# A change to a kernel

A Trainium2 kernel in raw Bass for eight cores. Each change is traced through the code before it is run; then its result is given, and at the end why.

## The inputs

From the reference program:

~~~python
D_MODEL = 1024
BATCH = 1
SEQ = 512
DEPTH = 2
CHUNK = 64
SC_WIDTH = D_MODEL // 2
SC_KERNEL = 3
GLA_HEADS = 4
GLA_DK = D_MODEL // 2 // GLA_HEADS
GLA_DV = D_MODEL // GLA_HEADS
GLA_RANK = 16
GLA_GATE_NORM = 16.0
CF_KERNEL = 31
MLP_HIDDEN = 4 * D_MODEL
EPS = 1e-6
GLA_KEY = GLA_HEADS * GLA_DK
GLA_VAL = GLA_HEADS * GLA_DV
AB_SPLIT = (SC_WIDTH, SC_WIDTH, SC_WIDTH, GLA_KEY, GLA_KEY, GLA_VAL, GLA_VAL, GLA_RANK)
AB_IN = sum(AB_SPLIT)
AB_MIX = SC_WIDTH + GLA_VAL
kernel_name = "hybrid_shortconv_gla_conformer_trunk"
_drawn_inputs = setup_inputs
def setup_inputs(seed: int = 0) -> dict:
    key = jax.random.key(seed)
    ks = iter(jax.random.split(key, 32))
    ne = (DEPTH + 1) // 2
    no = DEPTH // 2
    D = D_MODEL
    def nrm(shape, scale):
        return jax.random.normal(next(ks), shape, jnp.float32) * scale
    def gain(shape):
        return 1.0 + nrm(shape, 0.02)
    return {
        "x": nrm((BATCH, SEQ, D), 1.0),
        "norm_mix_pre": gain((DEPTH, D)),
        "norm_mix_post": gain((DEPTH, D)),
        "norm_mlp_pre": gain((DEPTH, D)),
        "norm_mlp_post": gain((DEPTH, D)),
        "ab_w_in": nrm((ne, D, AB_IN), D ** -0.5),
        "gla_w_gk2": nrm((ne, GLA_RANK, GLA_KEY), GLA_RANK ** -0.5),
        "gla_b_gk2": nrm((ne, GLA_KEY), 0.01),
        "sc_w_conv": nrm((ne, SC_KERNEL, SC_WIDTH), SC_KERNEL ** -0.5),
        "gla_norm_g": gain((ne, GLA_DV)),
        "ab_w_out": nrm((ne, AB_MIX, D), AB_MIX ** -0.5),
        "cf_w_pw1": nrm((no, D, 2 * D), D ** -0.5),
        "cf_b_pw1": nrm((no, 2 * D), 0.01),
        "cf_w_dw": nrm((no, CF_KERNEL, D), CF_KERNEL ** -0.5),
        "cf_b_dw": nrm((no, D), 0.01),
        "cf_ln_g": gain((no, D)),
        "cf_ln_b": nrm((no, D), 0.01),
        "cf_w_pw2": nrm((no, D, D), D ** -0.5),
        "cf_b_pw2": nrm((no, D), 0.01),
        "mlp_w1": nrm((DEPTH, D, MLP_HIDDEN), D ** -0.5),
        "mlp_w2": nrm((DEPTH, MLP_HIDDEN, D), MLP_HIDDEN ** -0.5),
    }
def setup_inputs(seed=0):
    import zlib
    import numpy as np
    out = dict(_drawn_inputs(seed))
    spreads = {}
    factors = {'norm_mix_post': 2.914,
     'norm_mlp_pre': 3.347,
     'norm_mlp_post': 10.866,
     'gla_b_gk2': 8.0,
     'gla_norm_g': 5.177,
     'cf_b_pw1': 8.0,
     'cf_b_dw': 5.486,
     'cf_ln_g': 24.762,
     'cf_ln_b': 49.831,
     'cf_b_pw2': 35.471}
    for name, (base, spread) in spreads.items():
        noise = np.random.default_rng([zlib.crc32(name.encode()), seed]).standard_normal(out[name].shape)
        drawn = base * np.exp(spread * noise) if base else spread * noise
        out[name] = __import__('jax').numpy.asarray(drawn.astype(out[name].dtype))
    for name, factor in factors.items():
        out[name] = (out[name] * factor).astype(out[name].dtype)
    return out
~~~

## The kernel

This version passes the check below. Parts that the changes do not touch are left out, as marked.

~~~python
from contextlib import ExitStack
import concourse.bass as bass
import numpy as np
from concourse import mybir
NCORES = 8
P = 128
D = 1024
SEQ = 512
KT = D // P
OWN = SEQ // NCORES
W = P
TILES = SEQ // P
WIN = TILES - 1
HEADS = 4
DK = D // 2 // HEADS
DV = D // HEADS
RANK = 16
QUAD = 32
RANK_ROWS = 2 * QUAD + RANK
KEY = HEADS * DK
SCW = D // 2
GATE_NORM = 16.0
CF_K = 31
HALO = CF_K - 1
CONV_IN = OWN + HALO
HID = 4 * D
HT = HID // P
EPS = 1e-6
LEVELS = 7
HALF = P // 2
CK = 4
CN = 512
CHUNK = CK * CN
STAGES = [("in_proj", 18), ("out_proj", 6), ("up0", 16), ("down0", 16), ("pw1", 8), ("pw2", 4), ("up1", 16), ("down1", 16)]
FIRST, _at = {}, 0
for _name, _n in STAGES:
    FIRST[_name] = _at
    _at += _n
CHUNKS = _at
RAW = 7
LATE_SLOTS = {20: RAW, 21: RAW + 1, 27: RAW + 2, FIRST["pw2"] + RAW + 3: RAW + 3, FIRST["pw2"] + RAW + 4: RAW + 4}
LATE_KB = (16, 24, 32, 44, 52)
SPLIT = 4
AHEAD = SPLIT - 1
def _slots():
    order, held, out = [(s, None) for s in range(RAW)], {}, []
    for i in range(CHUNKS):
        slot, before = (LATE_SLOTS[i], None) if i in LATE_SLOTS else order.pop(0)
        order.append((slot, i))
        held[slot] = held.get(slot, 0) + 1
        out.append((slot, held[slot], before))
    return out
SLOTS = _slots()
POOL_TAPS = 12
def pool_cols(i):
    if FIRST["pw2"] <= i < FIRST["pw2"] + 2:
        return 1792
    return 1024 if i < FIRST["up1"] else 896 if i < FIRST["down1"] else 768
GROUPS = ["k", "q", "sc_x", "sc_c", "sc_b", "v0", "v1", "gate0", "gate1"]
GROUP_COL = {"sc_x": 0, "sc_b": SCW, "sc_c": 2 * SCW, "q": 3 * SCW, "k": 3 * SCW + KEY,
             "v0": 3 * SCW + 2 * KEY, "v1": 3 * SCW + 2 * KEY + CN,
             "gate0": 3 * SCW + 2 * KEY + D, "gate1": 3 * SCW + 2 * KEY + D + CN}
LR_COL = 3 * SCW + 2 * KEY + 2 * D
GROUP_BANK = {"q": 7, "sc_x": 1, "sc_c": 2, "sc_b": 3, "v0": 0, "v1": 1, "gate0": 0, "gate1": 1}
VEC_SIZES = [("mix_pre", 2 * KT), ("mix_post", 2 * KT), ("mlp_pre", 2 * KT), ("mlp_post", 2 * KT),
# ... lines 66 to 71 left out
NVEC = _at
def build(nc, stream, x_t, x_tok, w_lr_in, w_gk2, b_gk2, vecs, squares, masks, halo_valid, b_pw2_rows, out_t):
    fp32, f32r, u8 = mybir.dt.float32, mybir.dt.float32r, mybir.dt.uint8
    ALU, ACT = mybir.AluOpType, mybir.ActivationFunctionType
    ctx = ExitStack()
    with ctx:
        def sb(name, shape, dt=fp32):
            return ctx.enter_context(nc.sbuf_tensor(name, shape, dt))
        def sem(name):
            return ctx.enter_context(nc.semaphore(name))
        raw, w_lo = [], []
        for i in range(RAW):
            with nc.sbuf_tensor(f"w_lo{i}", [P, CHUNK], f32r) as low_part:
                w_lo.append(low_part)
            raw.append(sb(f"raw{i}", [P, CHUNK]))
        w_hi = [sb(f"w_hi{i}", [P, CHUNK], f32r) for i in range(SPLIT)]
        x = sb("x", [P, KT, W])
        vec = sb("vec", [P, NVEC])
        sq_const = sb("sq_const", [P, 6 * P])
# ... lines 91 to 94 left out
        ss_o = sb("ss_o", [P, HEADS])
        ss_end = sb("ss_end", [P, 2])
        r_end = sb("r_end", [P, 1])
        arena_kb = 106
        def place(name, kb, shape, dt=fp32):
            with ExitStack() as below:
                if kb:
                    below.enter_context(nc.sbuf_tensor(name + "_below", [P, kb * 256], fp32))
                return below.enter_context(nc.sbuf_tensor(name, shape, dt))
        xk = place("xk", 0, [P, TILES - 1, D])
        xk_win = place("xk_win", 76, [P, D])
        hx_lo = place("hx_lo", 12, [P, TILES, KT, P], f32r)
        hx_hi = place("hx_hi", 28, [P, TILES, KT, P], f32r)
# ... lines 108 to 144 left out
        mix_lo = place("mix_lo", 6, [P, 12, P], f32r)
        mid_hi = place("mid_hi", 44, [P, HT, P], f32r)
        mid_lo = place("mid_lo", 60, [P, HT, P], f32r)
        mid_own = mid_lo
        y = place("y", 76, [P, D])
        sq = place("sq", 80, [P, KT, P])
        end_junk = place("end_junk", 84, [P, CN])
        b_rows = place("b_rows", 96, [P, D])
        z_tok = place("z_tok", 88, [P, 2, CN])
        z_sq = place("z_sq", 92, [P, 2, CN])
# ... lines 155 to 157 left out
        r_all = place("r_all", 10, [P, OWN])
        sel_r = place("sel_r", 86, [P, P])
        sq_sum = place("sq_sum", 87, [P, W])
        act_d = place("act_d", 11, [P, KT, OWN])
        a_hl = place("a_hl", 0, [P, KT, P], f32r)
        for i in range(len(LATE_SLOTS)):
            w_lo.append(place(f"w_lo{RAW + i}", LATE_KB[i], [P, CHUNK], f32r))
            raw.append(place(f"raw{RAW + i}", LATE_KB[i], [P, CHUNK]))
        prod = [place(f"prod{i}", 44 + 16 * i, [P, 2, CF_K * OWN]) for i in range(2)]
        prod_last = [place("prod_last_v", 76, [P, 2, (CF_K - POOL_TAPS) * OWN]), place("prod_last_p", 100, [P, 2, POOL_TAPS * OWN])]
        ctx.enter_context(nc.sbuf_tensor("arena", [P, arena_kb * 256], fp32))
        ps = ctx.enter_context(nc.psum_tensor("ps", [P, 8, 512], fp32))
# ... lines 170 to 172 left out
        after = sq_const[:, 3 * P:4 * P]
# ... lines 174 to 176 left out
        def vcol(name, c):
            return vec[:, VEC[name] + c:VEC[name] + c + 1]
        def vcols(name, c, n, m):
            return vec[:, VEC[name] + c:VEC[name] + c + n].rearrange("p (a i) -> p a i", i=1).broadcast_to([P, n, m])
        eps = vcol("eps", 0)
# ... lines 182 to 191 left out
        s_raw = [sem(f"s_raw{i}") for i in range(len(raw))]
# ... lines 193 to 196 left out
        s_used = sem("s_used")
# ... lines 198 to 265 left out
        s_h_hi = sem("s_h_hi")
        s_h_lo = sem("s_h_lo")
# ... lines 268 to 273 left out
        s_z_turned = sem("s_z_turned")
        s_own_relu = sem("s_own_relu")
        s_mid_hi = sem("s_mid_hi")
        s_own_square = sem("s_own_square")
        s_mid_lo = sem("s_mid_lo")
        s_pw1_out = sem("s_pw1_out")
        s_pw1_turned = sem("s_pw1_turned")
# ... lines 281 to 293 left out
        s_ln_bias = sem("s_ln_bias")
# ... lines 295 to 297 left out
        s_ln_rms = sem("s_ln_rms")
        s_ln_scaled = sem("s_ln_scaled")
        s_silu = sem("s_silu")
        s_a_hi = sem("s_a_hi")
        s_a_lo = sem("s_a_lo")
        block = ctx.enter_context(nc.Block())
        UP = (FIRST["up0"], FIRST["up1"])
        DOWN = (FIRST["down0"], FIRST["down1"])
        OUT, PW1, PW2 = FIRST["out_proj"], FIRST["pw1"], FIRST["pw2"]
        ENDS = [dict(last=(OUT + 3, OUT + 5), bank=(2, 3), gain=("mix_post", 0), pre=("mlp_pre", 0), bias=None, n=W),
# ... lines 308 to 310 left out
        def mlp_group(i, lag):
            for layer in range(2):
                g, odd = divmod(i - lag - UP[layer] - 1, 2)
                if not odd and 0 <= g < 8:
                    return layer, g
            return None
        def x_tokens(n):
            return x[:, :, W - n:]
        def squares_of(n):
            return flat(sq[:, :, :])[:, 0:KT * n].rearrange("p (a n) -> p a n", n=n)
        def products_of(g, t0, t1):
            buf, first = prod[g % 2], 0
            if g == 3:
                on_pool = t0 >= CF_K - POOL_TAPS
                buf, first = prod_last[on_pool], on_pool * (CF_K - POOL_TAPS)
            return buf[:, :, (t0 - first) * OWN:(t1 - first) * OWN]
# ... lines 327 to 339 left out
        VE_TAPS = CF_K - POOL_TAPS
        def tap_ranges(g):
            return ((0, VE_TAPS),) if g < 2 else ((0, VE_TAPS // 2), (VE_TAPS // 2, VE_TAPS))
        def parts_done(g):
            return sum(2 * len(tap_ranges(before)) for before in range(g))
        def at_level(lv):
            s = P >> lv
            return s, s // 2, halves(flat(b_t[:, :, :]), s)
        @block.sync
        def _(sp):
            def load(i):
                slot, _, before = SLOTS[i]
                if before is not None:
                    sp.wait_ge(s_used, before + 1)
                elif slot >= RAW + 3:
                    sp.wait_ge(s_tap_sums_ps, 2)
                    sp.wait_ge(s_tap_sums, 4)
                elif slot >= RAW:
                    sp.wait_ge(s_used, GROUPS.index("gate0") * 2)
                    if slot == RAW + 2:
                        sp.wait_ge(s_mix_lo, 5)
                sp.dma_start(raw[slot][:, :], stream[i]).then_inc(s_raw[slot], 16)
                if i == PW1 - RAW:
                    sp.wait_ge(s_b_rows_zero, 1)
                    sp.dma_start(b_rows[0:OWN, :], b_pw2_rows).then_inc(s_b_rows, 16)
            sp.dma_start(vec[:, :], vecs).then_inc(s_vec, 16)
            sp.dma_start(w_lr[:, :, :], w_lr_in).then_inc(s_lr_in, 16)
            for j in range(4):
                sp.dma_start(xt[:, :, 2 * j:2 * j + 2, :], x_t[:, :, 2 * j:2 * j + 2, :]).then_inc(s_xt[j], 16)
                if j == 0:
                    load(0)
            load(1)
            sp.dma_start(wgk2[:, :], w_gk2).then_inc(s_gk_in, 16)
            for t in range(TILES):
                sp.dma_start(xk[:, t, :] if t < WIN else xk_win[:, :], x_tok[t]).then_inc(s_xk[t], 16)
            sp.dma_start(b_gk[:, :], b_gk2).then_inc(s_bgk_in, 16)
            sp.dma_start(sq_const[:, :], squares).then_inc(s_const, 16)
            sp.dma_start(mask_in[:, :], masks).then_inc(s_mask, 16)
            sp.dma_start(valid[:, :], halo_valid).then_inc(s_mask, 16)
            for i in range(2, CHUNKS):
                load(i)
            for half in range(2):
                sp.wait_ge(s_x_new, 3 * KT + 4 * half + 4)
                sp.dma_start(out_t[:, 4 * half:4 * half + 4, :], x[:, 4 * half:4 * half + 4, W - OWN:]).then_inc(s_out, 16)
            sp.wait_ge(s_out, 32)
        @block.gpsimd
        def _(pool):
            X_COPY = GROUPS.index("sc_b") * 2 + 2
            nc.gpsimd.memset(scores[:, :, :], 0.0).then_inc(s_zeroed, 1)
            nc.gpsimd.memset(k_lv[:, :, :], 0.0).then_inc(s_zeroed, 1)
            for i in range(CHUNKS):
                if i == X_COPY:
                    for j in range(4):
                        pool.wait_ge(s_xt[j], 16)
                    nc.gpsimd.tensor_copy(x[:, :, :], xt[:, WIN, :, :]).then_inc(s_x_copied, 1)
                if i == 6:
                    pool.wait_ge(s_gates, 2)
                    nc.gpsimd.tensor_tensor(g_12[:, :], g_tok[:, 1, :], g_tok[:, 2, :], ALU.add).then_inc(s_g_12, 1)
                pool.wait_ge(s_hi, i + 1)
                s = i % SPLIT
                cols = slice(CHUNK - pool_cols(i), CHUNK)
                nc.gpsimd.tensor_tensor(w_lo[SLOTS[i][0]][:, cols], raw[SLOTS[i][0]][:, cols], w_hi[s][:, cols].bitcast(fp32),
                                        ALU.subtract).then_inc(s_lo_p, 1)
                if i == PW1 - 2 * RAW:
                    pool.wait_ge(s_mix_lo, 5)
                    nc.gpsimd.memset(b_rows[:, :], 0.0).then_inc(s_b_rows_zero, 1)
                for g in range(4):
                    if i == (PW1 + 7 if g else PW1 + 5):
                        pool.wait_ge(s_u_masked, g + 1)
                        if g == 2:
                            pool.wait_ge(s_tap_sums, 2)
                        for m in range(2):
                            tap_products(nc.gpsimd, g, m, CF_K - POOL_TAPS, CF_K).then_inc(s_prod_p, 1)
        @block.scalar
        def _(act):
            def split(i):
                if i >= CHUNKS:
                    return
                slot, times, _ = SLOTS[i]
                act.wait_ge(s_raw[slot], 16 * times)
                if i >= SPLIT:
                    act.wait_ge(s_used, i - SPLIT + 1)
                nc.scalar.activation(w_hi[i % SPLIT][:, :], raw[SLOTS[i][0]][:, :], ACT.Copy).then_inc(s_hi, 1)
            act.wait_ge(s_vec, 16)
            for kt in range(KT):
# ... lines 425 to 510 left out
            def softplus(i):
                if i == 1:
                    act.wait_ge(s_gk_abs, TILES)
                    nc.scalar.activation(softp[:, :, :], softp[:, :, :], ACT.Exp, scale=-1.0).then_inc(s_softplus, 1)
                if i == 2:
                    act.wait_ge(s_softplus, 1)
                    for half in range(2):
                        at = slice(2 * half, 2 * half + 2)
                        nc.scalar.activation(softp[:, at, :], softp[:, at, :], ACT.Ln, bias=1.0).then_inc(s_softplus, 1)
            def z_out(i):
                for g in range(4):
                    if i == PW1 + 2 * g + 2:
                        act.wait_ge(s_used, i)
                        act.wait_ge(s_h_rms, 2)
                        if g > 1:
                            act.wait_ge(s_pw1_turned, g - 1)
                        nc.scalar.activation(z_tok[:, g % 2, :], ps[:, (g + 2) % 4, :], ACT.Copy, scale=r_tok[:, :]).then_inc(s_pw1_out, 1)
            def end_sums(i):
                for n, e in enumerate(ENDS):
                    for half in range(2):
                        if i == e["last"][half] + (2, 1)[half]:
                            if e["n"] < W:
                                act.wait_ge(s_fold, 2 * (n - 2) + half + 1)
                                src = ps[:, 4 + half, :]
                            elif half == 0:
                                act.wait_ge(s_y, 2 * n + 1)
                                src = y[:, 0:CN]
                            else:
                                act.wait_ge(s_used, i)
                                src = ps[:, e["bank"][1], :]
                            if n or half:
                                act.wait_ge(s_y_squares, 2 * n + half)
                            nc.scalar.activation(end_junk[:, :], src, ACT.Square, accum_out=ss_end[:, half:half + 1]).then_inc(s_y_squares, 1)
                            act.wait_ge(s_y_squares, 2 * n + half + 1)
                            if half == 0:
                                nc.scalar.activation(ss_end[:, 0:1], ss_end[:, 0:1], ACT.Identity, bias=eps, scale=1.0 / D).then_inc(s_y_half_sum, 1)
                            else:
                                act.wait_ge(s_y_half_sum, n + 1)
                                nc.scalar.activation(r_end[:, :], ss_end[:, 1:2], ACT.Sqrt, bias=ss_end[:, 0:1], scale=1.0 / D).then_inc(s_y_root, 1)
                    if i == e["last"][1] + 3 and e["pre"]:
                        act.wait_ge(s_h_sum_ps, n + 1)
                        nc.scalar.activation(r_tok[:, :], ps[:, 5, 0:1], ACT.Sqrt, bias=eps, scale=1.0 / D).then_inc(s_h_root, 1)
            def end_x(i):
                for n, e in enumerate(ENDS):
                    if i == e["last"][1] + 1 and e["pre"]:
                        for m in range(KT):
                            act.wait_ge(s_x_new, KT * n + m + 1)
                            dst = hx_hi[:, WIN, m, 0:e["n"]]
                            nc.scalar.activation(dst, x_tokens(e["n"])[:, m, :], ACT.Copy, scale=vcol(e["pre"][0], e["pre"][1] + m)).then_inc(s_h_hi, 1)
                        src = x_tokens(e["n"]).rearrange("p a (r n) -> p a r n", r=1).broadcast_to([P, KT, W // e["n"], e["n"]])
                        dst = squares_of(W).rearrange("p a (r n) -> p a r n", n=e["n"])
                        nc.scalar.activation(dst, src, ACT.Square).then_inc(s_h_squares, 1)
            def mlp(i):
                at = mlp_group(i, 2)
                if at:
                    layer, g = at
                    if layer == 0:
                        act.wait_ge(s_z_turned, g + 1)
                        nc.scalar.activation(mid_hi[:, 4 * g:4 * g + 4, :], ps[:, 4 + g % 2, :].rearrange("p (a n) -> p a n", n=P),
                                             ACT.Copy).then_inc(s_mid_hi, 1)
                    else:
                        act.wait_ge(s_own_relu, g + 1)
                        nc.scalar.activation(mid_own[:, 4 * g:4 * g + 4, 0:OWN],
                                             z_sq[:, g % 2, 0:4 * OWN].rearrange("p (a n) -> p a n", n=OWN),
                                             ACT.Square).then_inc(s_mid_hi, 1)
            def conv_gates(i):
                for g in range(4):
                    if i == (PW1 + 2 * g + 3 if g < 3 else PW2):
                        act.wait_ge(s_pw1_turned, g + 1)
                        for m in range(2):
                            if g:
                                act.wait_ge(s_glu, 2 * (g - 1) + m + 1)
                            nc.scalar.activation(sg[:, m, :], ps[:, 4 + g % 2, (2 + m) * CONV_IN:(3 + m) * CONV_IN], ACT.Sigmoid,
                                                 bias=vcol("b_pw1", KT + 2 * g + m)).then_inc(s_glu_gate, 1)
            def conv(i):
                if i == PW2:
# ... lines 587 to 590 left out
                    act.wait_ge(s_var, 1)
                    nc.scalar.activation(r_all[:, 0:OWN], r_all[:, 0:OWN], ACT.Sqrt, bias=eps, scale=1.0 / D).then_inc(s_ln_root, 1)
                    for half in range(2):
                        at = slice(4 * half, 4 * half + 4)
                        act.wait_ge(s_ln_bias, half + 1)
                        nc.scalar.activation(act_d[:, at, :], act_d[:, at, :], ACT.Silu).then_inc(s_silu, 1)
                        act.wait_ge(s_silu, half + 1)
                        nc.scalar.activation(a_hl[:, at, 0:OWN], act_d[:, at, :], ACT.Copy).then_inc(s_a_hi, 1)
                    act.wait_ge(s_ln_bias, 2)
                    nc.scalar.activation(r_all[:, 0:1], r_all[:, 0:1], ACT.Sqrt)
            for i in range(CHUNKS + 2):
                mixer(i)
                end_sums(i)
# ... lines 604 to 611 left out
        @block.vector
        def _(dve):
            def split(i):
                if i >= CHUNKS:
                    return
                dve.wait_ge(s_hi, i + 1)
                s, cols = i % SPLIT, slice(0, CHUNK - pool_cols(i))
                nc.vector.tensor_tensor(w_lo[SLOTS[i][0]][:, cols], raw[SLOTS[i][0]][:, cols], w_hi[s][:, cols].bitcast(fp32),
                                        ALU.subtract).then_inc(s_lo_v, 1)
            dve.wait_ge(s_vec, 16)
            dve.wait_ge(s_lr_in, 16)
# ... lines 623 to 775 left out
            def end_copy(i):
                for n, e in enumerate(ENDS):
                    for half in range(2):
                        if i == e["last"][half] + 1:
                            dve.wait_ge(s_used, i)
                            if n and not half:
                                dve.wait_ge(s_y_turned, 2 * n)
                            src, at = ps[:, e["bank"][half], :], slice(half * CN, (half + 1) * CN)
                            if e["n"] == W and half:
                                dve.wait_ge(s_y_squares, 2 * n + 2)
                            if e["bias"]:
                                dve.wait_ge(s_b_rows, 16)
                                nc.vector.tensor_tensor(y[:, at], src, b_rows[:, at], ALU.add).then_inc(s_y, 1)
                            else:
                                nc.vector.tensor_copy(y[:, at], src).then_inc(s_y, 1)
                    if i == e["last"][1] + 1:
                        dve.wait_ge(s_y_root, n + 1)
                        nc.vector.reciprocal(r_end[:, :], r_end[:, :]).then_inc(s_y_rms, 1)
                        dve.wait_ge(s_y_rms, n + 1)
                        nc.vector.tensor_scalar(sel_r[:, 0:e["n"]], ident if e["n"] == W else fold, r_end[:, :], None, ALU.mult).then_inc(s_sel_r, 1)
                    if i == e["last"][1] + 2 and e["pre"]:
                        dve.wait_ge(s_h_squares, n + 1)
                        nc.vector.tensor_reduce(sq_sum[:, :], squares_of(W).rearrange("p a n -> p n a"),
                                                mybir.AxisListType.X, ALU.add).then_inc(s_x_squares_sum, 1)
                    if i == e["last"][1] + 3 and e["pre"]:
                        dve.wait_ge(s_h_root, n + 1)
                        nc.vector.reciprocal(r_tok[:, :], r_tok[:, :]).then_inc(s_h_rms, 1)
            def end_x(i):
                for n, e in enumerate(ENDS):
                    tok = e["n"]
                    if i == e["last"][1] + 1:
                        if n == 0:
                            dve.wait_ge(s_x_copied, 1)
                        def low(m):
                            gain = vcol(e["pre"][0], e["pre"][1] + m)
                            dve.wait_ge(s_h_hi, KT * n + m + 1)
                            dst = hx_lo[:, 0, m, :] if tok == W else hx_hi[:, WIN, m, OWN:]
                            nc.vector.scalar_tensor_tensor(dst, x_tokens(tok)[:, m, :], gain, hx_hi[:, WIN, m, 0:tok].bitcast(fp32),
                                                           ALU.mult, ALU.subtract).then_inc(s_h_lo, 1)
                        for m in range(KT):
                            dve.wait_ge(s_y_turned, 2 * n + m // 4 + 1)
                            nc.vector.scalar_tensor_tensor(x_tokens(tok)[:, m, :], ps[:, 6 + m // 4, m % 4 * tok:(m % 4 + 1) * tok],
                                                           vcol(e["gain"][0], e["gain"][1] + m), x_tokens(tok)[:, m, :],
                                                           ALU.mult, ALU.add).then_inc(s_x_new, 1)
                            if e["pre"] and m:
                                low(m - 1)
                        if e["pre"]:
                            low(KT - 1)
            def mid_low(i):
                at = mlp_group(i, 2)
                if at:
                    layer, g = at
                    n = 8 * layer + g
                    if layer == 0:
                        dve.wait_ge(s_mid_hi, n + 1)
                        nc.vector.tensor_tensor(mid_lo[:, 4 * g:4 * g + 4, :], ps[:, 4 + g % 2, :].rearrange("p (a n) -> p a n", n=P),
                                                mid_hi[:, 4 * g:4 * g + 4, :].bitcast(fp32), ALU.subtract).then_inc(s_mid_lo, 1)
                    else:
                        rl = z_sq[:, g % 2, 0:4 * OWN]
                        sq_z = z_sq[:, g % 2, 4 * OWN:8 * OWN]
                        dve.wait_ge(s_z_turned, n + 1)
                        nc.vector.tensor_scalar(rl, ps[:, 4 + g % 2, 0:4 * OWN], 0.0, None, ALU.max).then_inc(s_own_relu, 1)
                        dve.wait_ge(s_own_relu, g + 1)
                        nc.vector.tensor_tensor(sq_z, rl, rl, ALU.mult).then_inc(s_own_square, 1)
                        dve.wait_ge(s_own_square, g + 1)
                        dve.wait_ge(s_mid_hi, n + 1)
                        nc.vector.tensor_tensor(mid_own[:, 4 * g:4 * g + 4, OWN:], sq_z.rearrange("p (a n) -> p a n", n=OWN),
                                                mid_own[:, 4 * g:4 * g + 4, 0:OWN].bitcast(fp32), ALU.subtract).then_inc(s_mid_lo, 1)
            def z_out(i):
                at = mlp_group(i, 1)
                if at:
                    layer, g = at
                    n = 8 * layer + g
                    dve.wait_ge(s_used, i)
                    dve.wait_ge(s_h_rms, (1, 3)[layer])
                    if layer == 0:
                        nc.vector.tensor_scalar(z_tok[:, g % 2, :], ps[:, g % 4, :], r_tok[:, :], 0.0, ALU.mult, ALU.max).then_inc(s_z_relu, 1)
                        dve.wait_ge(s_z_relu, n + 1)
                        nc.vector.tensor_tensor(z_sq[:, g % 2, :], z_tok[:, g % 2, :], z_tok[:, g % 2, :], ALU.mult).then_inc(s_z_ready, 1)
                    else:
                        nc.vector.tensor_scalar(z_tok[:, g % 2, :], ps[:, g % 4, :], r_tok[:, :], None, ALU.mult).then_inc(s_z_ready, 1)
            def conv(i):
# ... lines 858 to 892 left out
                if i == PW2:
# ... lines 894 to 900 left out
                        nc.vector.scalar_tensor_tensor(d[:, at, :], mean, -1.0 / D, d[:, at, :], ALU.mult, ALU.add).then_inc(s_centred, 1)
                    dve.wait_ge(s_centred, 2)
                    nc.vector.tensor_tensor(act_d[:, :, :], d[:, :, :], vcols("ln_g", 0, KT, OWN), ALU.mult).then_inc(s_ln_gain, 1)
                    split(PW2)
                    dve.wait_ge(s_var_ps, 1)
                    nc.vector.tensor_reduce(r_all[:, 0:OWN], two(7), mybir.AxisListType.X, ALU.add).then_inc(s_var, 1)
                    dve.wait_ge(s_ln_root, 1)
                    nc.vector.reciprocal(r_all[:, 0:OWN], r_all[:, 0:OWN]).then_inc(s_ln_rms, 1)
                    dve.wait_ge(s_ln_rms, 1)
                    ra = r_all[:, 0:OWN].rearrange("p (a n) -> p a n", a=1).broadcast_to([P, 4, OWN])
                    for half in range(2):
                        at = slice(4 * half, 4 * half + 4)
                        dve.wait_ge(s_ln_gain, 1)
                        nc.vector.tensor_tensor(act_d[:, at, :], act_d[:, at, :], ra, ALU.mult).then_inc(s_ln_scaled, 1)
                        dve.wait_ge(s_ln_scaled, half + 1)
                        nc.vector.tensor_tensor(act_d[:, at, :], act_d[:, at, :], vcols("ln_b", 4 * half, 4, OWN), ALU.add).then_inc(s_ln_bias, 1)
                    for half in range(2):
                        at = slice(4 * half, 4 * half + 4)
                        dve.wait_ge(s_a_hi, half + 1)
                        nc.vector.tensor_tensor(a_hl[:, at, OWN:], act_d[:, at, :], a_hl[:, at, 0:OWN].bitcast(fp32), ALU.subtract).then_inc(s_a_lo, 1)
                    split(PW2 + 1)
                    split(PW2 + 2)
            for i in range(CHUNKS + 2):
                mixer(i)
                end_copy(i)
# ... lines 926 to 934 left out
        def _(pe):
            WARM_START, WARM_END, WARM_NORM = 8, 8, 6
            def keep_warm(n, bank, of=ident):
                for _ in range(n):
                    nc.tensor.matmul(ps[:, bank, 0:P], of, of, start=True, stop=True)
            def wait_chunk(i):
                pe.wait_ge(s_lo_v, i + 1)
                pe.wait_ge(s_lo_p, i + 1)
            def cols(i, a, part, c=0, n=CN):
                return (w_hi[i % SPLIT], w_lo[SLOTS[i][0]])[part][:, a * CN + c:a * CN + c + n]
            def product(out, hi, lo, i, a, start, stop, c=0, n=CN):
                nc.tensor.matmul(out, hi, cols(i, a, 0, c, n), start=start, stop=False)
                nc.tensor.matmul(out, lo, cols(i, a, 0, c, n), start=False, stop=False)
                return nc.tensor.matmul(out, hi, cols(i, a, 1, c, n), start=False, stop=stop)
            def product_own(out, hl, i, a, start, stop):
                nc.tensor.matmul(out, hl, cols(i, a, 0), start=start, stop=False)
                return nc.tensor.matmul(out, hl, cols(i, a, 1), start=False, stop=stop)
            h_hi = lambda kt: hx_hi[:, WIN, kt, :]
            h_lo = lambda kt: hx_lo[:, 0, kt, :]
            def mixer_before(i):
# ... lines 955 to 1072 left out
            def out_proj(i):
                half, k0 = ((0, 0), (1, 0), (0, 4), (0, 8), (1, 4), (1, 8))[i - OUT]
                if k0 == 0:
                    pe.wait_ge(s_mix_lo, 1)
                    pe.wait_ge(s_state, HEADS)
                else:
                    pe.wait_ge(s_mix_lo, 1 + 2 * (k0 // 4))
                for a in range(CK):
                    last = product(ps[:, 2 + half, :], mix_hi[:, k0 + a, :], mix_lo[:, k0 + a, :], i, a,
                                   start=k0 + a == 0, stop=k0 + a == 11)
                return last
            def from_h(i, bank, j, end_no, own):
                for a in range(CK):
                    kt = CK * j + a
                    pe.wait_ge(s_h_lo, KT * end_no + kt + 1)
                    if own:
                        last = product_own(ps[:, bank, :], hx_hi[:, WIN, kt, :], i, a, kt == 0, kt == KT - 1)
                    else:
                        last = product(ps[:, bank, :], h_hi(kt), h_lo(kt), i, a, kt == 0, kt == KT - 1)
                return last
            def up(layer, i):
                g, j = divmod(i - UP[layer], 2)
                if j == 0 and g >= 4:
                    pe.wait_ge(s_z_ready, 8 * layer + g - 3)
                return from_h(i, g % 4, j, 2 * layer, layer == 1)
            def down(layer, i):
                half, c = divmod(i - DOWN[layer], 8)
                if c == 0:
                    pe.wait_ge(s_z_ready, 8 * layer + 5 + half)
                pe.wait_ge(s_mid_lo, 8 * layer + c + 1)
                for a in range(CK):
                    kt = CK * c + a
                    if layer == 0:
                        last = product(ps[:, half, :], mid_hi[:, kt, :], mid_lo[:, kt, :], i, a, kt == 0, kt == HT - 1)
                    else:
                        last = product_own(ps[:, half, :], mid_own[:, kt, :], i, a, kt == 0, kt == HT - 1)
                return last
            def pw1(i):
                g, j = divmod(i - PW1, 2)
                return from_h(i, (g + 2) % 4, j, 1, False)
            def pw2(i):
                half, j = divmod(i - PW2, 2)
                pe.wait_ge(s_a_lo, j + 1)
                pe.wait_ge(s_pw1_out, 4)
                for a in range(CK):
                    kt = CK * j + a
                    last = product_own(ps[:, 2 + half, :], a_hl[:, kt, :], i, a, kt == 0, kt == KT - 1)
                return last
            def mlp_before(i):
                at = mlp_group(i, 2)
                if at:
                    layer, g = at
                    n = 8 * layer + g
                    pe.wait_ge(s_z_ready, n + 1)
                    if g > 1:
                        pe.wait_ge(s_mid_lo, n - 1)
                    for m in range(4):
                        if layer == 0:
                            last = nc.tensor.transpose(ps[:, 4 + g % 2, m * P:(m + 1) * P], z_sq[:, g % 2, m * P:(m + 1) * P], ident)
                        else:
                            last = nc.tensor.matmul(ps[:, 4 + g % 2, m * OWN:(m + 1) * OWN], z_tok[:, g % 2, m * P:(m + 1) * P], fold,
                                                    start=True, stop=True)
                    last.then_inc(s_z_turned, 1)
# ... lines 1136 to 1146 left out
                    def sums(bank, of, c0, c1):
                        for c in range(c0, c1, 2):
                            last = nc.tensor.matmul(ps[:, bank, 0:2 * OWN], ones, flat(of[:, c:c + 2, :]), start=c == 0, stop=c == KT - 2)
                        return last
# ... lines 1151 to 1199 left out
_INS = ["stream", "x_t", "x_tok", "w_lr_in", "w_gk2", "b_gk2", "vecs", "squares", "masks", "halo_valid", "b_pw2_rows"]
def _columns(a):
    return np.ascontiguousarray(a.reshape(-1, P).T)
def _shape_constants():
    j, i = np.arange(P)[:, None], np.arange(P)[None, :]
    squares = np.concatenate([np.ones((P, P)), np.eye(P), (j <= i) / GATE_NORM, (j > i) / GATE_NORM, np.ones((P, P)) / GATE_NORM,
                              np.tile(np.eye(OWN), (P // OWN, P // OWN))], axis=1).astype(np.float32)
    levels = []
    for lv in range(LEVELS):
        s = P >> lv
        n = np.arange(HALF)
        row = (n // (s // 2)) * s + s // 2 + n % (s // 2)
        levels.append((j // s == row // s) & (j % s < s // 2))
    return squares, np.concatenate([*levels, j == i], axis=1).astype(np.float32)
def _chunk(w, k0, c0, n=CN):
    return w[k0 * P:(k0 + CK) * P, c0:c0 + n].reshape(CK, P, n).transpose(1, 0, 2)
def _three(a, axis):
    gap = list(a.shape)
    gap[axis] = QUAD - RANK
    gap = np.zeros(gap, a.dtype)
    return np.concatenate([a, gap, a, gap, a], axis=axis)
# ... lines 1221 to 1225 left out
    def mlp(layer):
        up = [_chunk(a["mlp_w1"][layer], CK * j, CN * g) for g in range(8) for j in range(2)]
        return up + [_chunk(a["mlp_w2"][layer], CK * c, CN * half) for half in range(2) for c in range(8)]
# ... lines 1229 to 1236 left out
def kernel(**inputs):
# ... lines 1238 to 1244 left out
    cols = [_columns(p) for p in parts] + [np.full((P, 1), EPS, np.float32)]
# ... lines 1246 to 1260 left out
    args = [nc.dram_tensor(n, maps[0][n].shape, mybir.dt.from_np(maps[0][n].dtype), kind="ExternalInput").ap() for n in _INS]
    out_t = nc.dram_tensor("out_t", (P, KT, OWN), mybir.dt.float32, kind="ExternalOutput").ap()
# ... lines 1263 to 1267 left out
~~~

## The check

Each version is built for the chip and then run in the instruction-level simulator with its race detector on. The run must end, and the outputs must be finite and agree with the reference within bounds. A version can fail by a data race, a semaphore race, a deadlock, NaN or inf, wrong values, a read of memory that it has not written, or a refusal by the build. The simulator fills memory that was never written with NaN and refuses most reads of bytes that still belong to an earlier tile.

## Change 1, to the kernel above

~~~diff
--- before.py
+++ after.py
@@ -38,10 +38,13 @@
     _at += _n
 CHUNKS = _at
 RAW = 7
-LATE_SLOTS = {20: RAW, 21: RAW + 1, 27: RAW + 2, FIRST["pw2"] + RAW + 3: RAW + 3, FIRST["pw2"] + RAW + 4: RAW + 4}
-LATE_KB = (16, 24, 32, 44, 52)
 SPLIT = 4
 AHEAD = SPLIT - 1
+OWN_FROM = FIRST["pw2"]
+LATE_CHUNKS = [20, 21, 27] + [OWN_FROM + RAW + 3 + n for n in range(SPLIT + 3)] + [OWN_FROM + 21, OWN_FROM + 22]
+LATE_KB = [16, 24, 32] + [None] * SPLIT + [44, 52, 68, 0, 8]
+LATE_SLOTS = {chunk: RAW + n for n, chunk in enumerate(LATE_CHUNKS)}
+FROM_HI, FROM_TAPS, FROM_CONV = RAW + 3, RAW + 3 + SPLIT, RAW + 6 + SPLIT
 def _slots():
     order, held, out = [(s, None) for s in range(RAW)], {}, []
     for i in range(CHUNKS):
@@ -84,7 +87,11 @@
             with nc.sbuf_tensor(f"w_lo{i}", [P, CHUNK], f32r) as low_part:
                 w_lo.append(low_part)
             raw.append(sb(f"raw{i}", [P, CHUNK]))
-        w_hi = [sb(f"w_hi{i}", [P, CHUNK], f32r) for i in range(SPLIT)]
+        w_hi, raw_hi = [], []
+        for i in range(SPLIT):
+            with nc.sbuf_tensor(f"w_hi{i}", [P, CHUNK], f32r) as high_part:
+                w_hi.append(high_part)
+            raw_hi.append(sb(f"raw_hi{i}", [P, CHUNK]))
         x = sb("x", [P, KT, W])
         vec = sb("vec", [P, NVEC])
         sq_const = sb("sq_const", [P, 6 * P])
@@ -95,6 +102,7 @@
         ss_o = sb("ss_o", [P, HEADS])
         ss_end = sb("ss_end", [P, 2])
         r_end = sb("r_end", [P, 1])
+        r_idle = sb("r_idle", [P, 1])
         arena_kb = 106
         def place(name, kb, shape, dt=fp32):
             with ExitStack() as below:
@@ -145,7 +153,8 @@
         mix_lo = place("mix_lo", 6, [P, 12, P], f32r)
         mid_hi = place("mid_hi", 44, [P, HT, P], f32r)
         mid_lo = place("mid_lo", 60, [P, HT, P], f32r)
-        mid_own = mid_lo
+        mid_own = place("mid_own", 60, [P, HT, OWN])
+        h_own = place("h_own", 40, [P, KT, OWN])
         y = place("y", 76, [P, D])
         sq = place("sq", 80, [P, KT, P])
         end_junk = place("end_junk", 84, [P, CN])
@@ -159,10 +168,13 @@
         sel_r = place("sel_r", 86, [P, P])
         sq_sum = place("sq_sum", 87, [P, W])
         act_d = place("act_d", 11, [P, KT, OWN])
-        a_hl = place("a_hl", 0, [P, KT, P], f32r)
-        for i in range(len(LATE_SLOTS)):
-            w_lo.append(place(f"w_lo{RAW + i}", LATE_KB[i], [P, CHUNK], f32r))
-            raw.append(place(f"raw{RAW + i}", LATE_KB[i], [P, CHUNK]))
+        for i, kb in enumerate(LATE_KB):
+            if kb is None:
+                raw.append(raw_hi[RAW + i - FROM_HI])
+                continue
+            if RAW + i < FROM_HI:
+                w_lo.append(place(f"w_lo{RAW + i}", kb, [P, CHUNK], f32r))
+            raw.append(place(f"raw{RAW + i}", kb, [P, CHUNK]))
         prod = [place(f"prod{i}", 44 + 16 * i, [P, 2, CF_K * OWN]) for i in range(2)]
         prod_last = [place("prod_last_v", 76, [P, 2, (CF_K - POOL_TAPS) * OWN]), place("prod_last_p", 100, [P, 2, POOL_TAPS * OWN])]
         ctx.enter_context(nc.sbuf_tensor("arena", [P, arena_kb * 256], fp32))
@@ -274,7 +286,6 @@
         s_z_turned = sem("s_z_turned")
         s_own_relu = sem("s_own_relu")
         s_mid_hi = sem("s_mid_hi")
-        s_own_square = sem("s_own_square")
         s_mid_lo = sem("s_mid_lo")
         s_pw1_out = sem("s_pw1_out")
         s_pw1_turned = sem("s_pw1_turned")
@@ -298,8 +309,6 @@
         s_ln_rms = sem("s_ln_rms")
         s_ln_scaled = sem("s_ln_scaled")
         s_silu = sem("s_silu")
-        s_a_hi = sem("s_a_hi")
-        s_a_lo = sem("s_a_lo")
         block = ctx.enter_context(nc.Block())
         UP = (FIRST["up0"], FIRST["up1"])
         DOWN = (FIRST["down0"], FIRST["down1"])
@@ -351,9 +360,13 @@
                 slot, _, before = SLOTS[i]
                 if before is not None:
                     sp.wait_ge(s_used, before + 1)
-                elif slot >= RAW + 3:
+                elif slot >= FROM_CONV:
+                    sp.wait_ge(s_used, OWN_FROM + 4)
+                elif slot >= FROM_TAPS:
                     sp.wait_ge(s_tap_sums_ps, 2)
                     sp.wait_ge(s_tap_sums, 4)
+                elif slot >= FROM_HI:
+                    sp.wait_ge(s_used, OWN_FROM)
                 elif slot >= RAW:
                     sp.wait_ge(s_used, GROUPS.index("gate0") * 2)
                     if slot == RAW + 2:
@@ -387,7 +400,7 @@
             X_COPY = GROUPS.index("sc_b") * 2 + 2
             nc.gpsimd.memset(scores[:, :, :], 0.0).then_inc(s_zeroed, 1)
             nc.gpsimd.memset(k_lv[:, :, :], 0.0).then_inc(s_zeroed, 1)
-            for i in range(CHUNKS):
+            for i in range(OWN_FROM):
                 if i == X_COPY:
                     for j in range(4):
                         pool.wait_ge(s_xt[j], 16)
@@ -413,7 +426,7 @@
         @block.scalar
         def _(act):
             def split(i):
-                if i >= CHUNKS:
+                if i >= OWN_FROM:
                     return
                 slot, times, _ = SLOTS[i]
                 act.wait_ge(s_raw[slot], 16 * times)
@@ -555,7 +568,7 @@
                     if i == e["last"][1] + 1 and e["pre"]:
                         for m in range(KT):
                             act.wait_ge(s_x_new, KT * n + m + 1)
-                            dst = hx_hi[:, WIN, m, 0:e["n"]]
+                            dst = hx_hi[:, WIN, m, :] if e["n"] == W else h_own[:, m, :]
                             nc.scalar.activation(dst, x_tokens(e["n"])[:, m, :], ACT.Copy, scale=vcol(e["pre"][0], e["pre"][1] + m)).then_inc(s_h_hi, 1)
                         src = x_tokens(e["n"]).rearrange("p a (r n) -> p a r n", r=1).broadcast_to([P, KT, W // e["n"], e["n"]])
                         dst = squares_of(W).rearrange("p a (r n) -> p a r n", n=e["n"])
@@ -570,7 +583,7 @@
                                              ACT.Copy).then_inc(s_mid_hi, 1)
                     else:
                         act.wait_ge(s_own_relu, g + 1)
-                        nc.scalar.activation(mid_own[:, 4 * g:4 * g + 4, 0:OWN],
+                        nc.scalar.activation(mid_own[:, 4 * g:4 * g + 4, :],
                                              z_sq[:, g % 2, 0:4 * OWN].rearrange("p (a n) -> p a n", n=OWN),
                                              ACT.Square).then_inc(s_mid_hi, 1)
             def conv_gates(i):
@@ -594,10 +607,8 @@
                         at = slice(4 * half, 4 * half + 4)
                         act.wait_ge(s_ln_bias, half + 1)
                         nc.scalar.activation(act_d[:, at, :], act_d[:, at, :], ACT.Silu).then_inc(s_silu, 1)
-                        act.wait_ge(s_silu, half + 1)
-                        nc.scalar.activation(a_hl[:, at, 0:OWN], act_d[:, at, :], ACT.Copy).then_inc(s_a_hi, 1)
                     act.wait_ge(s_ln_bias, 2)
-                    nc.scalar.activation(r_all[:, 0:1], r_all[:, 0:1], ACT.Sqrt)
+                    nc.scalar.activation(r_idle[:, :], eps, ACT.Sqrt)
             for i in range(CHUNKS + 2):
                 mixer(i)
                 end_sums(i)
@@ -612,7 +623,7 @@
         @block.vector
         def _(dve):
             def split(i):
-                if i >= CHUNKS:
+                if i >= OWN_FROM:
                     return
                 dve.wait_ge(s_hi, i + 1)
                 s, cols = i % SPLIT, slice(0, CHUNK - pool_cols(i))
@@ -809,17 +820,16 @@
                         def low(m):
                             gain = vcol(e["pre"][0], e["pre"][1] + m)
                             dve.wait_ge(s_h_hi, KT * n + m + 1)
-                            dst = hx_lo[:, 0, m, :] if tok == W else hx_hi[:, WIN, m, OWN:]
-                            nc.vector.scalar_tensor_tensor(dst, x_tokens(tok)[:, m, :], gain, hx_hi[:, WIN, m, 0:tok].bitcast(fp32),
+                            nc.vector.scalar_tensor_tensor(hx_lo[:, 0, m, :], x_tokens(tok)[:, m, :], gain, hx_hi[:, WIN, m, :].bitcast(fp32),
                                                            ALU.mult, ALU.subtract).then_inc(s_h_lo, 1)
                         for m in range(KT):
                             dve.wait_ge(s_y_turned, 2 * n + m // 4 + 1)
                             nc.vector.scalar_tensor_tensor(x_tokens(tok)[:, m, :], ps[:, 6 + m // 4, m % 4 * tok:(m % 4 + 1) * tok],
                                                            vcol(e["gain"][0], e["gain"][1] + m), x_tokens(tok)[:, m, :],
                                                            ALU.mult, ALU.add).then_inc(s_x_new, 1)
-                            if e["pre"] and m:
+                            if e["pre"] and tok == W and m:
                                 low(m - 1)
-                        if e["pre"]:
+                        if e["pre"] and tok == W:
                             low(KT - 1)
             def mid_low(i):
                 at = mlp_group(i, 2)
@@ -831,16 +841,10 @@
                         nc.vector.tensor_tensor(mid_lo[:, 4 * g:4 * g + 4, :], ps[:, 4 + g % 2, :].rearrange("p (a n) -> p a n", n=P),
                                                 mid_hi[:, 4 * g:4 * g + 4, :].bitcast(fp32), ALU.subtract).then_inc(s_mid_lo, 1)
                     else:
-                        rl = z_sq[:, g % 2, 0:4 * OWN]
-                        sq_z = z_sq[:, g % 2, 4 * OWN:8 * OWN]
                         dve.wait_ge(s_z_turned, n + 1)
-                        nc.vector.tensor_scalar(rl, ps[:, 4 + g % 2, 0:4 * OWN], 0.0, None, ALU.max).then_inc(s_own_relu, 1)
-                        dve.wait_ge(s_own_relu, g + 1)
-                        nc.vector.tensor_tensor(sq_z, rl, rl, ALU.mult).then_inc(s_own_square, 1)
-                        dve.wait_ge(s_own_square, g + 1)
-                        dve.wait_ge(s_mid_hi, n + 1)
-                        nc.vector.tensor_tensor(mid_own[:, 4 * g:4 * g + 4, OWN:], sq_z.rearrange("p (a n) -> p a n", n=OWN),
-                                                mid_own[:, 4 * g:4 * g + 4, 0:OWN].bitcast(fp32), ALU.subtract).then_inc(s_mid_lo, 1)
+                        if g > 1:
+                            dve.wait_ge(s_mid_hi, n - 1)
+                        nc.vector.tensor_scalar(z_sq[:, g % 2, 0:4 * OWN], ps[:, 4 + g % 2, 0:4 * OWN], 0.0, None, ALU.max).then_inc(s_own_relu, 1)
             def z_out(i):
                 at = mlp_group(i, 1)
                 if at:
@@ -901,7 +905,6 @@
                         nc.vector.scalar_tensor_tensor(d[:, at, :], mean, -1.0 / D, d[:, at, :], ALU.mult, ALU.add).then_inc(s_centred, 1)
                     dve.wait_ge(s_centred, 2)
                     nc.vector.tensor_tensor(act_d[:, :, :], d[:, :, :], vcols("ln_g", 0, KT, OWN), ALU.mult).then_inc(s_ln_gain, 1)
-                    split(PW2)
                     dve.wait_ge(s_var_ps, 1)
                     nc.vector.tensor_reduce(r_all[:, 0:OWN], two(7), mybir.AxisListType.X, ALU.add).then_inc(s_var, 1)
                     dve.wait_ge(s_ln_root, 1)
@@ -914,12 +917,6 @@
                         nc.vector.tensor_tensor(act_d[:, at, :], act_d[:, at, :], ra, ALU.mult).then_inc(s_ln_scaled, 1)
                         dve.wait_ge(s_ln_scaled, half + 1)
                         nc.vector.tensor_tensor(act_d[:, at, :], act_d[:, at, :], vcols("ln_b", 4 * half, 4, OWN), ALU.add).then_inc(s_ln_bias, 1)
-                    for half in range(2):
-                        at = slice(4 * half, 4 * half + 4)
-                        dve.wait_ge(s_a_hi, half + 1)
-                        nc.vector.tensor_tensor(a_hl[:, at, OWN:], act_d[:, at, :], a_hl[:, at, 0:OWN].bitcast(fp32), ALU.subtract).then_inc(s_a_lo, 1)
-                    split(PW2 + 1)
-                    split(PW2 + 2)
             for i in range(CHUNKS + 2):
                 mixer(i)
                 end_copy(i)
@@ -938,6 +935,10 @@
                 for _ in range(n):
                     nc.tensor.matmul(ps[:, bank, 0:P], of, of, start=True, stop=True)
             def wait_chunk(i):
+                if i >= OWN_FROM:
+                    slot, times, _ = SLOTS[i]
+                    pe.wait_ge(s_raw[slot], 16 * times)
+                    return
                 pe.wait_ge(s_lo_v, i + 1)
                 pe.wait_ge(s_lo_p, i + 1)
             def cols(i, a, part, c=0, n=CN):
@@ -946,9 +947,9 @@
                 nc.tensor.matmul(out, hi, cols(i, a, 0, c, n), start=start, stop=False)
                 nc.tensor.matmul(out, lo, cols(i, a, 0, c, n), start=False, stop=False)
                 return nc.tensor.matmul(out, hi, cols(i, a, 1, c, n), start=False, stop=stop)
-            def product_own(out, hl, i, a, start, stop):
-                nc.tensor.matmul(out, hl, cols(i, a, 0), start=start, stop=False)
-                return nc.tensor.matmul(out, hl, cols(i, a, 1), start=False, stop=stop)
+            def product_own(bank, of, i, a, kt, n):
+                at = slice(OWN * (kt % 2), OWN * (kt % 2) + OWN)
+                return nc.tensor.matmul(ps[at, bank, :], of, raw[SLOTS[i][0]][:, a * CN:(a + 1) * CN], start=kt < 2, stop=kt >= n - 2)
             h_hi = lambda kt: hx_hi[:, WIN, kt, :]
             h_lo = lambda kt: hx_lo[:, 0, kt, :]
             def mixer_before(i):
@@ -1084,10 +1085,11 @@
             def from_h(i, bank, j, end_no, own):
                 for a in range(CK):
                     kt = CK * j + a
-                    pe.wait_ge(s_h_lo, KT * end_no + kt + 1)
                     if own:
-                        last = product_own(ps[:, bank, :], hx_hi[:, WIN, kt, :], i, a, kt == 0, kt == KT - 1)
+                        pe.wait_ge(s_h_hi, KT * end_no + kt + 1)
+                        last = product_own(bank, h_own[:, kt, :], i, a, kt, KT)
                     else:
+                        pe.wait_ge(s_h_lo, KT * end_no + kt + 1)
                         last = product(ps[:, bank, :], h_hi(kt), h_lo(kt), i, a, kt == 0, kt == KT - 1)
                 return last
             def up(layer, i):
@@ -1099,24 +1101,24 @@
                 half, c = divmod(i - DOWN[layer], 8)
                 if c == 0:
                     pe.wait_ge(s_z_ready, 8 * layer + 5 + half)
-                pe.wait_ge(s_mid_lo, 8 * layer + c + 1)
+                pe.wait_ge((s_mid_lo, s_mid_hi)[layer], 8 * layer + c + 1)
                 for a in range(CK):
                     kt = CK * c + a
                     if layer == 0:
                         last = product(ps[:, half, :], mid_hi[:, kt, :], mid_lo[:, kt, :], i, a, kt == 0, kt == HT - 1)
                     else:
-                        last = product_own(ps[:, half, :], mid_own[:, kt, :], i, a, kt == 0, kt == HT - 1)
+                        last = product_own(half, mid_own[:, kt, :], i, a, kt, HT)
                 return last
             def pw1(i):
                 g, j = divmod(i - PW1, 2)
                 return from_h(i, (g + 2) % 4, j, 1, False)
             def pw2(i):
                 half, j = divmod(i - PW2, 2)
-                pe.wait_ge(s_a_lo, j + 1)
+                pe.wait_ge(s_silu, j + 1)
                 pe.wait_ge(s_pw1_out, 4)
                 for a in range(CK):
                     kt = CK * j + a
-                    last = product_own(ps[:, 2 + half, :], a_hl[:, kt, :], i, a, kt == 0, kt == KT - 1)
+                    last = product_own(2 + half, act_d[:, kt, :], i, a, kt, KT)
                 return last
             def mlp_before(i):
                 at = mlp_group(i, 2)
@@ -1125,7 +1127,7 @@
                     n = 8 * layer + g
                     pe.wait_ge(s_z_ready, n + 1)
                     if g > 1:
-                        pe.wait_ge(s_mid_lo, n - 1)
+                        pe.wait_ge(*((s_own_relu, g - 1) if layer else (s_mid_lo, n - 1)))
                     for m in range(4):
                         if layer == 0:
                             last = nc.tensor.transpose(ps[:, 4 + g % 2, m * P:(m + 1) * P], z_sq[:, g % 2, m * P:(m + 1) * P], ident)
~~~

### Trace

1. The diff, hunk by hunk.
- Constants: OWN_FROM = 64, twelve late chunks, new LATE_KB, FROM_HI/FROM_TAPS/FROM_CONV.
- Allocation: `raw_hi{i}` takes the addresses of `w_hi{i}`; new `r_idle`; `mid_own` gets its own fp32 tile at 60 KB; `h_own` at 40 KB; `a_hl` dropped; `raw` and `w_lo` lists rebuilt.
- Semaphores `s_own_square`, `s_a_hi`, `s_a_lo` removed.
- SP: new first-load waits for slots 10-13, 14-16, 17-18.
- Pool loop and the ACT and DVE `split` stop at chunk 64.
- ACT: `h_own`, `mid_own`, `r_idle` become destinations; the `a_hl` copy goes.
- DVE: `low` only for tok == W; layer-1 `mid_low` keeps only the relu; conv loses the `a_hl` subtraction and three splits.
- PE: `wait_chunk` uses `s_raw` from chunk 64; `product_own` is one fp32 matmul into half the partitions; waits in `from_h`, `down`, `pw2`, `mlp_before` change.

2. Slot numbers. Stages start at 0, 18, 24, 40, 56, 64, 68, 84; CHUNKS = 100. LATE_CHUNKS = 20, 21, 27, 74..80, 85, 86: twelve, matching 3+4+5 entries of LATE_KB. FROM_HI = 10, FROM_TAPS = 14, FROM_CONV = 17. Running `_slots`: from chunk 28 the order is 4,5,7,8,6,0,1,2,3,9 with period 10. Chunk 64 takes slot 1, 67 slot 9, 73 slot 0, 74-77 slots 10-13, 78-80 slots 14-16, 81 slot 1 (before 64), 84 slot 9 (before 67), 85-86 slots 17-18, 87 slot 4 (before 68), 93 slot 10 (before 74), 99 slot 16 (before 80). Does `w_lo` (now length 10) get indexed too far? Chunks below 64 use only slots 0-9, and later chunks never touch `w_lo`. The index stays in range, and `raw` has 19 entries, as has `s_raw`.

3. Is `raw_hi` overwritten while `w_hi` is still in use? load(74) runs `sp.wait_ge(s_used, OWN_FROM)`, value 64. The last users are chunks 60-63: ACT writes, DVE and Pool subtract (PE waited on `s_lo_v` and `s_lo_p`), PE multiplies. ACT `split` returns from 64 on, so no later writer exists. The wait covers all of them.

4. Slots 14-16 lie at 44-52, 52-60 and 68-76 KB. prod[0] covers 44-59.5, prod[1] 60-75.5, prod_last_v 76-85.5. The new place is 68-76, inside prod[1], used by g = 1 only. The SP waits for `s_tap_sums_ps` 2 and `s_tap_sums` 4. Pool's `pool.wait_ge(s_tap_sums, 2)` before g = 2 rewrites prod[0] suggests that two increments cover g = 0, so four cover more than g = 0. The increments themselves are in lines left out; this is what the printed lines show. `mid_own` is 32*64*4 = 8 KB at 60-68, between slots 15 and 16, with no overlap; `y` starts at 76.

5. Slots 17 and 18 cover 0-16 KB, which holds act_d (11-13), r_all (10-10.25) and hx_lo tile 0 (12-16). First load waits `s_used` 68, the end of pw2. PE read act_d in pw2 after `s_silu`, which follows `s_ln_bias`, which follows the r_all reads. Could ACT's idle Sqrt still touch r_all? It now writes `r_idle[:, :]` from `eps`, so no. hx_lo tile 0 was last read by pw1, and its end-2 writer is gone. Other tenants of 0-16 KB are in left-out placements; conv buffers feeding pw2 are finished by then through the same chain.

6. Reuse of a slot. load(81) waits `s_used` 65, load(87) 69, load(99) 81. PE waits `s_raw[slot]` at 16*times, and the next DMA on a slot starts only after the slot's chunk has been used, so the count cannot be met by another DMA's partial increments. That obeys the Trainium skill's DMA page: only the full 16 means landed, and one semaphore per in-flight slot.

7. Can SP's queue stall for ever? load(74) needs chunk 63; load(78) needs tap sums, which depend on pw1 only; load(85) needs chunk 67. Chunks 64-73 are issued before load(74), so pw2 has its data. No cycle appears.

8. Pool to 64: tap products at i = 61 and 63, b_rows memset at 42, the x copy and g_12 early: all below 64. `s_hi` reaches 64, and the Pool and DVE waits reach at most 64. PE's `s_lo` waits reach 64 as well. The removed DVE calls `split(PW2)` onward would have returned at once. Nothing is left waiting for 65.

9. `product_own`: `ps[at, bank, :]` with at = 0:64 for even kt, 64:128 for odd. Stationary [128, 64] fp32, moving [128, 512] fp32, output 64 by 512 fp32: one bank. Column start 64 is a multiple of 32. Does the second `start` (kt = 1) clear the first group's bits? The PSUM page says a first_mm clears the bank times the quadrants written; quadrants 0-1 and 2-3 are separate, and it calls groups in different quadrants independent. kt = 0 and 1 start, n-2 and n-1 stop, for n = 8 and n = 32. The groups add correctly, and `last` is the later one in an order that the TensorE page gives as program order for completion.

10. Meaning of the rows. Before, rows 0-63 held the high part's product and 64-127 the low part's; now even-kt and odd-kt sums. `fold` is a tiled eye(64), adding row j and j+64, so the sum is the same product. The pw2 bias sits in `b_rows[0:OWN]` with zeros below, added once. r_tok covers both halves, because squares are repeated W/n times. The values agree.

11. h_own: 8*64*4 = 2 KB at 40-42, over hx_hi tile WIN (40-44). ACT writes it at i = 68 after `s_x_new` 17, which follows y_turned and so pw2 and pw1's reads. PE up1 waits `s_h_hi` 16+kt+1, where `s_h_hi` counts 8 per end with end_no = 2. Bank reuse by up1 of banks 2 and 3 follows the same chain through `s_x_new`. The dropped `s_h_lo` at end 2 has no printed waiter left.

12. Layer-1 MLP. DVE relu writes z_sq[g%2], waiting `s_mid_hi` n-1 = 8+g-1 for g > 1, so ACT's square of g-2 is done. PE's matmuls against `fold` wait `s_own_relu` g-1, so the relu of g-2 has read bank 4+g%2, whose only reader is that relu. First trip: 9; last: 16; eight ACT increments on top of eight from layer 0 give 16. In down, half 1 repeats waits already met. z_tok reuse is held by DVE's earlier `s_z_turned` wait for g-2 in `mid_low`, at an iteration before its rewrite. No gap.

13. pw2 waits `s_silu` j+1; half j of act_d is written by that Silu. act_d half 1 is other bytes, so DVE work there does not meet PE's reads. r_idle adds four bytes and seven semaphores come against three removed; the full totals are not printed but the growth is small.

14. Weighing. No fault was found on the printed lines. The riskiest new accesses are slot 16 over prod[1], closed by `sp.wait_ge(s_tap_sums_ps, 2)` and `sp.wait_ge(s_tap_sums, 4)` so far as printed, and slots 17-18 at 0-16 KB, closed by `sp.wait_ge(s_used, OWN_FROM + 4)`. What remains is an unseen tenant there, or a builder rule on fp32 outputs at partition 64, which the Trainium skill does not forbid. The forecast is that it will pass.

Verdict before the run: it passes the check (chance of passing: 83 in 100).

### Result

The version passed the check. It also gave the right result on a Trainium2 chip.

## Why change 1 passed

A near version failed with a data race:

~~~text
RaceCondition: Single-core race (core 0)
WRITE(raw18) without proper synchronization with prior op WRITE(r_all) which is Activation instruction #185, but this WRITE is only synchronized with Activation instructions through #184. The current op is SDMA packets on HWDGE queue of SP (qSPDynamicHW) engines 0,1,2,3,4,5,6,7,8,9,10,11,12,13,14,15 (#102 on engine 0).
Prior Instruction I-864 : ACT Activation wait:S[s_ln_bias]>=2 out=[dt.float32@r_all_set:[[64, 128], [1, 1]]] in=[dt.float32@r_all_set:[[64, 128], [1, 1]], 0, 1, 0] func=ActivationFunctionType.Sqrt 
[cut]
~~~

From that version to this one:

~~~diff
--- before.py
+++ after.py
@@ -103,4 +103,5 @@
         ss_end = sb("ss_end", [P, 2])
         r_end = sb("r_end", [P, 1])
+        r_idle = sb("r_idle", [P, 1])
         arena_kb = 106
         def place(name, kb, shape, dt=fp32):
@@ -608,5 +609,5 @@
                         nc.scalar.activation(act_d[:, at, :], act_d[:, at, :], ACT.Silu).then_inc(s_silu, 1)
                     act.wait_ge(s_ln_bias, 2)
-                    nc.scalar.activation(r_all[:, 0:1], r_all[:, 0:1], ACT.Sqrt)
+                    nc.scalar.activation(r_idle[:, :], eps, ACT.Sqrt)
             for i in range(CHUNKS + 2):
                 mixer(i)
~~~

The likeliest break is slot 18, newly placed at 8-16 KB. It covers `r_all` (256 bytes at 10 KB) and `act_d` (11-13 KB), which the convolution uses until pw2. `load(86)` waits only `sp.wait_ge(s_used, OWN_FROM + 4)`. That count comes from PE, and pw2 learns of ACT through `pe.wait_ge(s_silu, j + 1)`. SP's order against ACT thus reaches the second `Silu` and no further.

The last ACT instruction of that block is a `Sqrt` whose value nobody reads and which increments nothing. In the near version it wrote `r_all[:, 0:1]`, and the message pairs it exactly: `WRITE(raw18)` against `WRITE(r_all)`, Activation instruction #185, ordered only through #184 (likely that second `Silu`). In the passing version `nc.scalar.activation(r_idle[:, :], eps, ACT.Sqrt)` writes `r_idle`, which `sb` allocates outside the arena, and reads `eps`, a column of `vec`. Its bytes are under no slot, so no order is needed.

The rule comes from the code and the message: a wait covers an engine only up to the instruction whose increment it counts, and a later instruction on that queue is uncovered. Before change 1 the same `Sqrt` wrote `r_all`, but no slot lay there: `LATE_KB` was `(16, 24, 32, 44, 52)`. The near version was not run on a chip as far as shown.

The trace in hindsight. The forecast was right. Step 5 decided it: it asks whether ACT's idle `Sqrt` could still touch `r_all` and closes with `r_idle`. Step 14 says too little where it has slots 17-18 "closed by `sp.wait_ge(s_used, OWN_FROM + 4)`": the near version has that wait and raced, so the `r_idle` line is needed too. Step 4 is false in "inside prod[1]": slot 16 is 68-76 KB, `prod[1]` ends at 75.5 KB. Step 5 has two false clauses. `hx_lo` tile 0 had no end-2 writer to lose: for `tok` below W the old `low` wrote `hx_hi[:, WIN, m, OWN:]`. The other tenants of 0-16 KB are not all in left-out placements either: `xk` (0-12 KB) and `mix_lo` (6-12 KB) are printed.

Steps 4 and 7 rested on left-out tap-sum lines, step 5 on unseen tenants of 0-16 KB, and step 11's i = 68 on a left-out `ENDS` entry. The pass finds no race there in the simulator, and the build accepted fp32 outputs at partition 64. The chip run gave the right result.

To carry over. When a DMA slot is laid over bytes that an engine used earlier, look for instructions on that engine after the last increment the DMA's wait rests on, including ones whose result is never read, and check where they read and write.
